# Transformer layers with stick-breaking and forgetting attention, pooling, and feed-forward blocks

A Trainium2 kernel in raw Bass, and a series of changes to it. Each change is traced through the code, then its result is given.

The kernel walks a list of phases (feed-forward, attention, pooling) over 16 meta tokens and 512 sequence tokens, streaming weights through a four-slot ring and splitting each into a high and a low part for the products. In the attention phase each of four head pairs takes eight steps: `scores` writes stick-breaking and forgetting logits to PSUM, ACT and DVE turn them into `weight` and `probs`, the Pool engine masks, and `values` accumulates into `o_main` and writes `o_first`. PE runs `scores` for the current step, `sticks` and `turn` one step behind, and `values` three steps behind, while most per-step buffers alternate on `g % 2`. SP stages the queries, keys and values of the next head pair by DMA into buffers indexed by `e`. Ordering between engines, and between dependent instructions of ACT or of DVE, comes from explicit semaphore counts, many of which grow with `c = STEPS * hp + g`.

## The inputs

The reference program's inputs, by name, type and shape:

~~~text
x: float32 [1, 512, 1024]
meta_tokens: float32 [16, 1024]
g_ffn1: float32 [2, 1024]
w_ffn1_in: float32 [2, 1024, 5632]
w_ffn1_out: float32 [2, 2816, 1024]
g_mix: float32 [2, 1024]
g_ffn2: float32 [2, 1024]
w_ffn2_in: float32 [2, 1024, 5632]
w_ffn2_out: float32 [2, 2816, 1024]
w_attn_in: float32 [1, 1024, 3080]
b_forget: float32 [1, 8]
w_attn_out: float32 [1, 1024, 1024]
w_pool: float32 [1, 4, 256, 256]
pool_scale: float32 [1, 1024]
g_final: float32 [1024]
~~~

## The kernel

This version passes the check below. Parts that the changes do not touch are left out, as marked.

~~~python
import concourse.bass as bass
from concourse import mybir
from contextlib import ExitStack
import numpy as np
F32 = mybir.dt.float32
F32R = mybir.dt.float32r
ACT = mybir.ActivationFunctionType
ALU = mybir.AluOpType
AXX = mybir.AxisListType.X
P = 128
D = 1024
DK = D // P
META = 16
SEQ = 512
T = META + SEQ
HALF = T // 2
FF = 2816
FT = FF // P
BLOCKS = [8, 8, 6]
HD = 64
NH = 8
SCALE = HD ** -0.5
WINDOWS = (2, 4, 8, 16)
EPS = 1e-6
RING = 4
UNIT = 8 * P
AHEAD = 2
QT = 5
MASKED = -3.0e38
BAND = P + max(WINDOWS) - 1
STEPS = 8
G_FFN1, G_MIX, G_FFN2, G_FINAL, G_POOL = (0, 1), (2, 3), (4, 5), 6, 7
class Phase:
    def __init__(self, kind, n0, t0, x0, s0, xg0, gain, which, layer, last, swapped):
        self.kind, self.n0, self.t0, self.x0, self.s0, self.xg0 = kind, n0, t0, x0, s0, xg0
        self.gain, self.which, self.layer, self.last, self.swapped = gain, which, layer, last, swapped
        self.blocks = []
def plan():
    out, n, t, x, s, xg = [], 0, 0, DK, 0, DK
    order = [("ffn", 0, 0, G_MIX[0]), ("attn", 0, 0, G_FFN2[0]), ("ffn", 1, 0, G_FFN1[1]),
             ("ffn", 0, 1, G_MIX[1]), ("pool", 0, 1, G_FFN2[1]), ("ffn", 1, 1, None)]
    swapped = False
    for at, (kind, which, layer, gain) in enumerate(order):
# ... lines 44 to 52 left out
        elif kind == "attn":
            n += 24 + DK
            swapped = not swapped
        else:
            n += 4
            swapped = not swapped
        x += DK
        s += 1
        xg += DK if gain is not None else 0
    return out, n
def trunk(nc, x, meta_tokens, g_ffn1, w_ffn1_in, w_ffn1_out, g_mix, g_ffn2, w_ffn2_in, w_ffn2_out,
          w_attn_in, b_forget, w_attn_out, w_pool, pool_scale, g_final, out):
    PHASES, UNITS = plan()
# ... lines 66 to 68 left out
    with ctx:
        def sb(name, shape, dt=F32, at=ctx):
            return at.enter_context(nc.sbuf_tensor(name, shape, dt))
        def sem(name):
            return ctx.enter_context(nc.semaphore(name))
# ... lines 74 to 118 left out
        head_v = [sb(f"head_v{i}", [P, 2, QT, HD], F32, late) for i in range(2)]
        stats = sb("stats", [P, 3, 4], F32, late)
        turned_p = [sb(f"turned_p{i}", [P, QT, P], F32, late) for i in range(2)]
        first_probs = sb("first_probs", [P, META], F32, late)
# ... lines 123 to 131 left out
        c_dram = nc.dram_tensor("c_dram", [2, NH, T], F32).ap()
        B = ((b0_hi, b0_lo), (b1_hi, b1_lo))
        psum = [ctx.enter_context(nc.psum_tensor(f"pair{i}", [P, 2, 512], F32)) for i in range(4)]
# ... lines 135 to 177 left out
        FINAL_X = PHASES[-1].x0
        def xg_base(ph):
            return ph.xg0
        (fg_landed, wf_split, fg_mm, fg_step, fg_act, c_stored, vt_turned, vt_even, vt_odd, aug_ones,
         z_done, abs_done, exp_done, ln_done, sp_done, sp_masked, sticks_done, w_done, w_masked, sb_pv,
         s_done, s_masked, max_done, p_exp, p_inv, p_done, p_turned, pt_out, fx_pv, stick_ready,
         o_hi, o_split, v_pad) = (sem(n) for n in (
             "fg_landed wf_split fg_mm fg_step fg_act c_stored vt_turned vt_even vt_odd aug_ones "
             "z_done abs_done exp_done ln_done sp_done sp_masked sticks_done w_done w_masked sb_pv "
             "s_done s_masked max_done p_exp p_inv p_done p_turned pt_out fx_pv stick_ready "
             "o_hi o_split v_pad").split())
        first_masked, first_max, first_exp, first_inv, first_p, first_zero, stick_tail = (sem(n) for n in (
# ... lines 190 to 193 left out
        def halves(ph_last):
            if ph_last:
                return [(0, 0, SEQ, META)]
            return [(0, 0, HALF, 0), (1, 0, HALF, HALF)]
        def pair_of(i, last=False):
            return psum[i][:, 0, :] if last else psum[i][:, :, 0:HALF]
        def tok(ap, last=False):
            return ap[:, META:T] if last else ap.rearrange("p (a b) -> p a b", a=2)
        def stick_tile(g):
            s = g % 4
            k0 = (3 - s) * P
            return k0, max(k0, META), T - max(k0, META)
        def stick_cols(g):
            return stick_tile(g)[2] + (2 * META if g % 4 == 0 else 0)
        def z_psum(g):
            return psum[0][:, g % 2, :]
        def fox_tile(g):
            return META + (g % 4) * P, 2 * META + P - META + (g % 4) * P
        def s_psum(g):
            return psum[1][:, 0, :] if g % 2 == 0 else psum[2][:, :, :].rearrange("p a b -> p (a b)")
        FIRST_S = 384
        FIRST_T = 2 * P
        o_main = psum[3]
        o_first = psum[1][:, 1, 0:2 * META].rearrange("p (a b) -> p a b", a=2)
        def count_ge(eng, sem_, count, apart=False):
            if isinstance(count, int) and count <= 0:
                return
            if apart:
                wait_apart(eng, sem_, count)
            else:
                eng.wait_ge(sem_, count)
        def steps(eng, step, drain):
            for g in range(STEPS):
                step(0, g, True)
            with eng.Fori(1, NH // 2) as hp:
                for g in range(STEPS):
                    step(hp, g, False)
            drain()
        def before(hp, g, lag, first):
            if g >= lag:
                return hp, g - lag
            return None if first else (hp - 1, g - lag + STEPS)
        def v_bank(r):
            bank = r + 3 if r < QT else 6 + (r + 1) % 2
            return psum[bank // 2][:, bank % 2, :]
        def v_turned_out(eng, r, copy):
            kind, jt = r // QT, r % QT
            _, kn = key_tile(jt)
            eng.wait_ge(vt_turned, r + 1)
            if jt == QT - 1:
                eng.wait_ge(v_pad, 1)
            copy(v_tok[0:kn, kind, jt, :], v_bank(r)[0:kn, :]).then_inc(vt_odd if r % 2 else vt_even, 1)
        def key_tile(jt):
            return jt * P, min(P, T - jt * P)
        def stage_heads(sp, ph):
            def stage_qk(hp, e):
                rows = slice(HD * e, HD * (e + 1))
                head = 2 * hp + e
                def put(dst, src):
                    sp.dma_start(dst, src).then_inc(staged[e], 16)
                put(sb_q[e][:, :], qkv[rows, bass.ds(hp, 1), :].rearrange("p a t -> p (a t)"))
                put(sb_k[e][:, 0:T], qkv[rows, bass.ds(hp + 4, 1), :].rearrange("p a t -> p (a t)"))
                put(fx_q[e][0:HD, :], qkv[rows, bass.ds(hp + 12, 1), :].rearrange("p a t -> p (a t)"))
                put(fx_k[e][0:HD, :], qkv[rows, bass.ds(hp + 16, 1), :].rearrange("p a t -> p (a t)"))
                put(fx_q[e][HD + 1:HD + 2, :], c_dram[0, bass.ds(head, 1), :])
                put(fx_k[e][HD:HD + 1, :], c_dram[1, bass.ds(head, 1), :])
            def stage_v(hp, e):
                for kind in range(2):
                    sp.dma_start(head_v[e][:, kind, :, :],
                                 v_tok[:, kind, :, bass.ds((2 * hp + e) * HD, HD)]).then_inc(staged_v[e], 16)
            sp.wait_ge(drained, ph.n0 + 20)
            sp.wait_ge(c_stored, 32)
            sp.wait_ge(aug_ones, 6)
            stage_qk(0, 0)
            stage_qk(0, 1)
            sp.wait_ge(vt_even, QT)
            sp.wait_ge(vt_odd, QT)
            stage_v(0, 0)
            stage_v(0, 1)
            with sp.Fori(1, 4) as hp:
                for e in range(2):
                    sp.wait_ge(s_done, STEPS * (hp - 1) + 4 * (e + 1))
                    stage_qk(hp, e)
                    sp.wait_ge(fx_pv, STEPS * (hp - 1) + 4 * (e + 1))
                    stage_v(hp, e)
        def o_tile(t, hp, kind):
            return t[:, bass.ds(hp + 4 * kind, 1), META:T].rearrange("p a t -> p (a t)")
        def o_firsts(t, hp):
            return t[:, :, :].rearrange("p (a b) t -> p a b t", a=2)[:, :, bass.ds(hp, 1), 0:META].rearrange(
                "p a b t -> p a (b t)")
        def attn_pe(pe, ph, product, sums, X, A):
            def group(i, first=False):
                for j in range(4):
                    if first and j == 3:
                        pe.wait_ge(root_ready, ph.s0 + 1)
                    if first and j == 2:
                        pe.wait_ge(fg_step, 1)
                    product(ph.n0 + 4 * i + j, j, DK, X, False, xg_ready if first and j == 0 else None, ph.xg0 - DK)
                    if first and j == 0:
                        sums(ph.s0, ph.x0, ph.n0, False)
                        pe.wait_ge(wf_split, 2)
                        for k in range(DK):
                            for w, v in ((wf_hi, 0), (wf_hi, 1), (wf_lo, 0)):
                                for e in range(2):
                                    mm = nc.tensor.matmul(psum[2][0:NH, e, 0:HALF], w[:, k, :],
                                                          X[v][:, k, e * HALF:(e + 1) * HALF],
                                                          start=(k == 0 and w is wf_hi and v == 0),
                                                          stop=(k == DK - 1 and w is wf_lo))
                        mm.then_inc(fg_mm, 1)
            group(0, True)
            with pe.Fori(1, 6) as i:
                group(i)
            def turn_v(r):
                kind, jt = r // QT, r % QT
# ... lines 308 to 318 left out
            def scores(hp, g):
                e, s, c = g // 4, g % 4, STEPS * hp + g
                k0, q0, nq = stick_tile(g)
                count_ge(pe, w_done, c - 1)
                if s == 0:
                    pe.wait_ge(staged[e], 96 * hp + 96)
                z = z_psum(g)
                mm = nc.tensor.matmul(z[:, 0:nq], sb_k[e][:, k0:k0 + P], sb_q[e][:, q0:T], start=True, stop=True)
                if s == 0:
                    nc.tensor.matmul(z[:, nq:nq + META], sb_k[e][:, SEQ:SEQ + P], sb_q[e][:, SEQ:T],
                                     start=False, stop=True, skip_group_check=True)
                    mm = nc.tensor.matmul(z[:, nq + META:nq + 2 * META], sb_k[e][:, 0:P], sb_q[e][:, 0:META],
                                          start=False, stop=True, skip_group_check=True)
                mm.then_inc(z_done, 1)
                q0, nk = fox_tile(g)
                count_ge(pe, pt_out, c - 1)
                sc = s_psum(g)
                for c0, c1 in ((0, min(nk, 512)), (512, nk)):
                    if c1 > c0:
                        mm = nc.tensor.matmul(sc[:, c0:c1], fx_q[e][:, q0:q0 + P], fx_k[e][:, c0:c1],
                                              start=True, stop=True)
                if s == 0:
                    mm = nc.tensor.matmul(sc[:, FIRST_S:FIRST_S + META], fx_q[e][:, 0:P], fx_k[e][:, 0:META],
                                          start=True, stop=True)
                mm.then_inc(s_done, 1)
            def sticks(hp, g):
                e, s, c = g // 4, g % 4, STEPS * hp + g
                k0, q0, nq = stick_tile(g)
                z = z_psum(g)
                pe.wait_ge(sp_masked, c + 1)
                if s > 0:
                    pe.wait_ge(stick_ready, c + 1)
                nc.tensor.matmul(z[:, 0:stick_cols(g)], neg_tri[:, :], softplus[g % 2][:, 0:stick_cols(g)],
                                 start=False, stop=True, skip_group_check=True)
                if s == 0:
                    later, c0 = softplus[g % 2][:, nq:nq + META], P
                else:
                    later, c0 = stick[:, k0 + P:T], k0 + P - q0
                nc.tensor.matmul(z[:, c0:nq], neg_ones[:, :], later, start=False, stop=True,
                                 skip_group_check=True).then_inc(sticks_done, 1)
            def turn(hp, g):
                e, s, c = g // 4, g % 4, STEPS * hp + g
                q0, nk = fox_tile(g)
                pe.wait_ge(p_done, c + 1)
                if s == 0:
                    pe.wait_ge(first_exp, 2 * hp + e + 1)
                sc = s_psum(g)
                for b in range(s + 2):
                    c1 = min(b * P + P, T)
                    mm = nc.tensor.transpose(sc[0:c1 - b * P, b * P:b * P + P], probs[g % 2][:, b * P:c1], ident[:, :])
                if s == 0:
                    pe.wait_ge(first_p, 2 * hp + e + 1)
                    mm = nc.tensor.transpose(sc[0:META, FIRST_T:FIRST_T + P], first_probs[:, :], ident[:, :])
                mm.then_inc(p_turned, 1)
            def values(hp, g):
                e, s, c = g // 4, g % 4, STEPS * hp + g
                k0, q0, nq = stick_tile(g)
                rows = slice(HD * e, HD * (e + 1))
                w = weight[g % 2]
                if g == 0:
                    count_ge(pe, o_split, 3 * hp)
                if s == 0:
                    pe.wait_ge(staged_v[e], 32 * hp + 32)
                pe.wait_ge(w_masked, c + 1)
                mm = nc.tensor.matmul(o_main[rows, 0, q0 - META:SEQ], head_v[e][:, 0, 3 - s, :], w[:, 0:nq],
                                      start=(s == 0), stop=True, skip_group_check=True)
                if s == 0:
                    nc.tensor.matmul(o_main[rows, 0, SEQ - META:SEQ], head_v[e][:, 0, QT - 1, :], w[:, nq:nq + META],
                                     start=False, stop=True, skip_group_check=True)
                    mm = nc.tensor.matmul(o_first[rows, 0, :], head_v[e][:, 0, 0, :], w[:, nq + META:nq + 2 * META],
                                          start=True, stop=True)
                mm.then_inc(sb_pv, 1)
                pe.wait_ge(pt_out, c + 1)
                q0, nk = fox_tile(g)
                for b in range(s + 2):
                    kb = min(P, nk - b * P)
                    mm = nc.tensor.matmul(o_main[rows, 1, q0 - META:q0 - META + P], head_v[e][0:kb, 1, b, :],
                                          turned_p[g % 2][0:kb, b, :], start=(b == 0), stop=(b == s + 1),
                                          skip_group_check=True)
                if s == 0:
                    mm = nc.tensor.matmul(o_first[rows, 1, :], head_v[e][0:META, 1, 0, :], first_turned[0:META, :],
                                          start=True, stop=True)
                mm.then_inc(fx_pv, 1)
            def pe_step(hp, g, first):
                v, t = before(hp, g, 3, first), before(hp, g, 1, first)
                if first and g == 1:
                    for r in range(QT, 2 * QT):
                        turn_v(r)
                    pe.wait_ge(vt_odd, 1)
                    pe.wait_ge(vt_even, 2)
                scores(hp, g)
                if t is not None:
                    sticks(*t)
                if v is not None and g != 3:
                    values(*v)
                if t is not None:
                    turn(*t)
                if g == 3:
                    if first:
                        pe.wait_ge(vt_even, QT)
                        pe.wait_ge(vt_odd, QT)
                    values(*v)
            def pe_drain():
                last = NH // 2 - 1
                values(last, 5)
                sticks(last, 7)
                turn(last, 7)
                values(last, 6)
                values(last, 7)
            steps(pe, pe_step, pe_drain)
            n1 = ph.n0 + 24
            pe.wait_ge(o_split, 3 * NH // 2)
            with pe.Fori(0, 2) as i:
                for j in range(4):
                    product(n1 + 4 * i + j, j, DK, X, False)
        def attn_act(act, ph, split, tail, root, X, A):
            act.wait_ge(fg_landed, 32)
            nc.scalar.activation(wf_hi[:, :, :], wf_raw[:, :, :], ACT.Copy).then_inc(wf_split, 1)
            for j in range(4):
                for ahead in splits_of(True, j):
                    split(ph.n0 + j + ahead, (j + ahead) % RING)
                if j == 0:
                    root(ph.s0, False)
            act.wait_ge(fg_step, 2)
            nc.scalar.activation(fg_abs, fg, ACT.Abs).then_inc(fg_act, 1)
            act.wait_ge(fg_act, 1)
            nc.scalar.activation(fg_abs, fg_abs, ACT.Exp, scale=-1.0).then_inc(fg_act, 1)
            act.wait_ge(fg_act, 2)
            nc.scalar.activation(fg_abs, fg_abs, ACT.Ln, bias=1.0).then_inc(fg_act, 1)
            with act.Fori(1, 6) as i:
                for j in range(4):
                    split(ph.n0 + 4 * i + j + AHEAD, (j + AHEAD) % RING)
            nc.scalar.preload_act_table_set("natural_log_exp_and_others")
            act.wait_ge(first_zero, 1)
            def copy(dst, src):
                return nc.scalar.activation(dst, src, ACT.Copy)
            for r in range(1, QT, 2):
                v_turned_out(act, r, copy)
            def act_step(hp, g, first):
                s, c = g % 4, STEPS * hp + g
                if g == 3 and not first:
                    o_upper(hp - 1)
                b = log1p[g % 2][:, 0:stick_cols(g)]
                act.wait_ge(z_done, c + 1)
                count_ge(act, sp_done, c - 1)
                nc.scalar.activation(b, z_psum(g)[:, 0:stick_cols(g)], ACT.Abs).then_inc(abs_done, 1)
                act.wait_ge(abs_done, c + 1)
                nc.scalar.activation(b, b, ACT.Exp, scale=-1.0).then_inc(exp_done, 1)
                act.wait_ge(exp_done, c + 1)
                nc.scalar.activation(b, b, ACT.Ln, bias=1.0).then_inc(ln_done, 1)
                t = before(hp, g, 1, first)
                if t is not None:
                    stick_weight(*t)
                q0, nk = fox_tile(g)
                act.wait_ge(max_done, c + 1)
                if s == 0:
                    act.wait_ge(first_max, 2 * hp + g // 4 + 1)
                count_ge(act, p_turned, c - 1)
                nc.scalar.activation(probs[g % 2][:, 0:nk], s_psum(g)[:, 0:nk], ACT.Exp, bias=stats[:, g % 2, 0:1],
                                     accum_out=stats[:, g % 2, 1:2]).then_inc(p_exp, 1)
                if s == 0:
                    nc.scalar.activation(first_probs[0:META, :], s_psum(g)[0:META, FIRST_S:FIRST_S + META], ACT.Exp,
                                         bias=stats[0:META, 2, 0:1], accum_out=stats[0:META, 2, 1:2]).then_inc(first_exp, 1)
                if first and g == 0:
                    for r in range(QT, 2 * QT, 2):
                        v_turned_out(act, r, copy)
            def stick_weight(hp, g):
                c = STEPS * hp + g
                act.wait_ge(sticks_done, c + 1)
                count_ge(act, sb_pv, c - 1)
                nc.scalar.activation(weight[g % 2][:, 0:stick_cols(g)], z_psum(g)[:, 0:stick_cols(g)],
                                     ACT.Exp).then_inc(w_done, 1)
            def o_upper(hp):
                wait_apart(act, fx_pv, STEPS * hp + STEPS)
                for kind in range(2):
                    nc.scalar.activation(o_tile(X[0], hp, kind), o_main[:, kind, :], ACT.Copy).then_inc(o_hi, 1)
                nc.scalar.activation(o_firsts(X[0], hp), o_first, ACT.Copy).then_inc(o_hi, 1)
            def act_drain():
                stick_weight(NH // 2 - 1, 7)
                o_upper(NH // 2 - 1)
            steps(act, act_step, act_drain)
            n1 = ph.n0 + 24
            nc.scalar.preload_act_table_set("sqrt_and_others")
            split(n1 + AHEAD, AHEAD)
            with act.Fori(0, 2) as i:
                for j in range(4):
                    n = n1 + 4 * i + j
                    split(n + AHEAD + 1, (j + AHEAD + 1) % RING)
                    wait_apart(act, drained, n + 1)
                    tail(4 * i + j, ph.x0 + 4 * i + j, A, ph.gain, 0)
        def attn_dve(dve, ph, split, tail, inverse, X, A):
            dve.wait_ge(wf_split, 1)
            nc.vector.tensor_tensor(wf_lo[:, :, :], wf_raw[:, :, :], wf_hi[:, :, :], ALU.subtract).then_inc(wf_split, 1)
            def group(i, first=False):
                for j in range(4):
                    n = ph.n0 + 4 * i + j
                    for ahead in splits_of(first, j):
# ... lines 516 to 526 left out
                    if first and j == 0:
                        dve.wait_ge(fg_step, 1)
                        nc.vector.tensor_scalar(fg, fg, bf_col[:, 0:1], None, ALU.add).then_inc(fg_step, 1)
                        nc.vector.memset(fg_one, 1.0).then_inc(fg_step, 1)
            group(0, True)
            dve.wait_ge(fg_act, 3)
            dve.wait_ge(fg_step, 3)
            nc.vector.scalar_tensor_tensor(fg, fg, 0.0, fg_abs, ALU.min, ALU.subtract).then_inc(fg_step, 1)
            dve.wait_ge(fg_step, 4)
            nc.vector.tensor_tensor_scan(fg_sum, fg_one, fg, 0.0, ALU.mult, ALU.add).then_inc(fg_step, 1)
            dve.wait_ge(fg_step, 5)
            nc.vector.tensor_scalar(fg_neg, fg_sum, -1.0, None, ALU.mult).then_inc(fg_step, 1)
            with dve.Fori(1, 6) as i:
                group(i)
            for r in range(0, QT, 2):
                v_turned_out(dve, r, nc.vector.tensor_copy)
            def dve_step(hp, g, first):
                e, s, c = g // 4, g % 4, STEPS * hp + g
                if g == 3 and not first:
                    o_lower(hp - 1)
                q0, nk = fox_tile(g)
                sc = s_psum(g)
                dve.wait_ge(s_done, c + 1)
                diag = sc[:, q0:q0 + P]
                nc.vector.tensor_tensor(diag, diag, causal[:, :], ALU.add).then_inc(s_masked, 1)
                if s == 0:
                    diag = sc[0:META, FIRST_S:FIRST_S + META]
                    nc.vector.tensor_tensor(diag, diag, causal[0:META, 0:META], ALU.add).then_inc(first_masked, 1)
                dve.wait_ge(s_masked, c + 1)
                nc.vector.tensor_reduce(stats[:, g % 2, 0:1], sc[:, 0:nk], AXX, ALU.max, negate=True).then_inc(max_done, 1)
                if s == 0:
                    dve.wait_ge(first_masked, 2 * hp + e + 1)
                    nc.vector.tensor_reduce(stats[0:META, 2, 0:1], diag, AXX, ALU.max, negate=True).then_inc(first_max, 1)
                w = stick_cols(g)
                dve.wait_ge(ln_done, c + 1)
                nc.vector.scalar_tensor_tensor(softplus[g % 2][:, 0:w], z_psum(g)[:, 0:w], 0.0, log1p[g % 2][:, 0:w],
                                               ALU.max, ALU.add).then_inc(sp_done, 1)
                if s > 0:
                    _, q1, nq = stick_tile(g - 1)
                    count_ge(dve, sticks_done, c)
                    dve.wait_ge(sp_masked, c)
                    dve.wait_ge(stick_ready, c)
                    if s == 1:
                        nc.vector.tensor_tensor(stick[:, SEQ:T], stick[:, SEQ:T], softplus[(g - 1) % 2][:, nq:nq + META],
                                                ALU.add).then_inc(stick_tail, 1)
                        dve.wait_ge(stick_tail, 2 * hp + e + 1)
                    nc.vector.tensor_tensor(stick[:, q1:T], stick[:, q1:T], softplus[(g - 1) % 2][:, 0:nq],
                                            ALU.add).then_inc(stick_ready, 1)
                t = before(hp, g, 1, first)
                if t is not None:
                    fox_turned(*t)
                dve.wait_ge(p_exp, c + 1)
                nc.vector.reciprocal(stats[:, g % 2, 2:3], stats[:, g % 2, 1:2]).then_inc(p_inv, 1)
                dve.wait_ge(p_inv, c + 1)
                p = probs[g % 2][:, 0:nk]
                nc.vector.tensor_scalar(p, p, stats[:, g % 2, 2:3], None, ALU.mult).then_inc(p_done, 1)
                if s == 0:
                    dve.wait_ge(first_exp, 2 * hp + e + 1)
                    nc.vector.reciprocal(stats[0:META, 2, 2:3], stats[0:META, 2, 1:2]).then_inc(first_inv, 1)
                    dve.wait_ge(first_inv, 2 * hp + e + 1)
                    nc.vector.tensor_scalar(first_probs[0:META, :], first_probs[0:META, :], stats[0:META, 2, 2:3], None,
                                            ALU.mult).then_inc(first_p, 1)
                if first and g == 0:
                    for r in range(QT + 1, 2 * QT, 2):
                        v_turned_out(dve, r, nc.vector.tensor_copy)
            def fox_turned(hp, g):
                s, c = g % 4, STEPS * hp + g
                dve.wait_ge(p_turned, c + 1)
                count_ge(dve, fx_pv, c - 1)
                src = s_psum(g)
                if s == 0:
# ... lines 598 to 603 left out
            def o_lower(hp):
                for kind in range(2):
                    dve.wait_ge(o_hi, 3 * hp + kind + 1)
                    nc.vector.tensor_tensor(o_tile(X[1], hp, kind), o_main[:, kind, :], o_tile(X[0], hp, kind),
                                            ALU.subtract).then_inc(o_split, 1)
                dve.wait_ge(o_hi, 3 * hp + 3)
                nc.vector.tensor_tensor(o_firsts(X[1], hp), o_first, o_firsts(X[0], hp), ALU.subtract).then_inc(o_split, 1)
            def dve_drain():
                fox_turned(NH // 2 - 1, 7)
                o_lower(NH // 2 - 1)
# ... lines 614 to 629 left out
        def wait_apart(eng, sem_, count):
            if not isinstance(count, int):
                count = eng.to_reg(count)
            eng.wait_ge(consts, 8)
            eng.wait_ge(sem_, count)
        def splits_of(first, j):
            return [[3, 4], [4], [], []][j] if first else [AHEAD]
        def z_pair(a):
            return (a + 1) % 4
        @block.sync
        def _(sp):
            def fetch_x(c):
                cols = slice(c * 2 * P, (c + 1) * 2 * P)
                sp.dma_start(x_in[:, :, cols], x[0, :, cols].rearrange("(a p) d -> p a d", p=P)).then_inc(x_landed[c], 16)
            fetch_x(0)
            sp.dma_start(meta_in[:, :], meta_tokens).then_inc(meta_landed, 16)
            def strip(w, r0, nk, c0, width=P):
                return w[r0:r0 + nk * P, bass.ds(c0, width)].rearrange("(k p) c -> p k c", p=P)
            def dst(j, nk, width=P):
                return raw[j][:, 0:nk * width].rearrange("p (k c) -> p k c", c=width)
            def fetch_to(n, j, nk, src, width=P):
                if not isinstance(n, int) or n >= RING:
                    sp.wait_ge(lo_ready, n - RING + 1)
                sp.dma_start(dst(j, nk, width), src).then_inc(landed[j], 16)
            for ph in PHASES:
                if ph.kind == "ffn":
                    wi, wo = w_in[ph.which][ph.layer], w_out[ph.which][ph.layer]
                    for n0, t0, f0, nf in ph.blocks:
                        def in_group(i):
                            for j in range(4):
                                if isinstance(i, int) and n0 == 0 and j == 3:
                                    for c in range(1, 4):
                                        fetch_x(c)
                                c = (f0 + 2 * i + j // 2) * P + (j % 2) * FF
                                fetch_to(n0 + 4 * i + j, j, DK, strip(wi, 0, DK, c))
                        in_group(0)
                        with sp.Fori(1, nf // 2) as i:
                            in_group(i)
                        with sp.Fori(0, 2) as i:
                            for j in range(4):
                                fetch_to(n0 + 2 * nf + 4 * i + j, j, nf,
                                         strip(wo, f0 * P, nf, (4 * i + j) * P))
                elif ph.kind == "attn":
                    sp.dma_start(wf_raw[:, :, :], w_attn_in[0, :, 6 * SEQ:6 * SEQ + NH].rearrange("(k p) c -> p k c", p=P))\
                      .then_inc(fg_landed, 16)
                    sp.dma_start(bf_col[:, :], b_forget.rearrange("l h -> h l")).then_inc(fg_landed, 16)
                    with sp.Fori(0, 6) as i:
                        for j in range(4):
                            fetch_to(ph.n0 + 4 * i + j, j, DK, strip(w_attn_in[0], 0, DK, (4 * i + j) * P))
                    for i in range(2):
                        for j in range(4):
                            fetch_to(ph.n0 + 24 + 4 * i + j, j, DK, strip(w_attn_out[0], 0, DK, (4 * i + j) * P))
                        if i == 0:
                            stage_heads(sp, ph)
                else:
                    for j in range(4):
                        fetch_to(ph.n0 + j, j, 2, w_pool[0, j].rearrange("(k p) c -> p k c", p=P), 2 * P)
            for t in range(SEQ // P):
                for half, done in ((0, y_first), (1, y_second)):
                    cols = slice(half * 512, (half + 1) * 512)
                    sp.wait_ge(done, t + 1)
                    sp.dma_start(out[0, t * P:(t + 1) * P, cols], y_out[:, t, cols]).then_inc(y_stored, 16)
            sp.wait_ge(y_stored, 32 * (SEQ // P))
        def land_wait(eng, n, j):
            eng.wait_ge(landed[j], (n - j) * (16 // RING) + 16)
        @block.scalar
        def _(act):
# ... lines 697 to 701 left out
            def split(n, j):
                if isinstance(n, int) and n >= UNITS:
                    return
                land_wait(act, n, j)
                if not isinstance(n, int) or n >= RING:
                    act.wait_ge(unit_done, n - RING + 1)
                nc.scalar.activation(w_hi[j][:, :], raw[j][:, :], ACT.Copy).then_inc(hi_ready, 1)
            def tail(m, x1, X, gain, lo):
                v = h[:, m, lo:T]
                if gain is not None:
                    nc.scalar.activation(X[0][:, m, lo:T], v, ACT.Copy,
                                         scale=gains[:, gain * DK + m:gain * DK + m + 1] if isinstance(m, int)
# ... lines 714 to 719 left out
            def root(s, last):
                act.wait_ge(sums_done, s + 1)
                lo = META if last else 0
                nc.scalar.activation(tok(sq[:, :], last), pair_of(3, last), ACT.Sqrt, scale=1.0 / D,
                                     bias=eps_col[:, 0:1]).then_inc(root_ready, 1)
            act.wait_ge(consts, 8)
            nc.scalar.preload_act_table_set("sqrt_and_others")
# ... lines 727 to 735 left out
            for ph in PHASES:
                X, A = B[ph.swapped], B[not ph.swapped]
# ... lines 738 to 778 left out
                else:
                    split(ph.n0 + 3, 3)
                    act.wait_ge(sums_done, ph.s0 + 1)
                    nc.scalar.activation(root_col[:, 0:4], psum[0][:, 0, 0:4], ACT.Sqrt, scale=1.0 / D, bias=eps_col[:, 0:1])
                    nc.scalar.activation(root_col[0:META, 4:5], psum[0][0:META, 0, 4:5], ACT.Sqrt, scale=1.0 / D,
                                         bias=eps_col[0:META, 0:1]).then_inc(root_ready, 1)
                    act.wait_ge(rinv_ready, ph.s0 + 1)
                    for a in range(QT):
# ... lines 787 to 804 left out
            nc.scalar.activation(root_col[:, 0:4], psum[3][:, 1, 0:4], ACT.Sqrt, scale=1.0 / D,
                                 bias=eps_col[:, 0:1]).then_inc(root_ready, 1)
            act.wait_ge(rinv_ready, len(PHASES) + 1)
            for t in range(SEQ // P):
# ... lines 809 to 811 left out
        def _(dve):
            def split(n, j):
                if isinstance(n, int) and n >= UNITS:
                    return
                dve.wait_ge(hi_ready, n + 1)
                nc.vector.tensor_tensor(w_lo[j][:, :], raw[j][:, :], w_hi[j][:, :], ALU.subtract).then_inc(lo_ready, 1)
            def tail_gained(m, xg1, X, gain, lo):
                if gain is not None:
                    dve.wait_ge(xg_hi_ready, xg1 + 1)
                    g = gains[:, gain * DK + m:gain * DK + m + 1] if isinstance(m, int) else gains[:, bass.ds(m + gain * DK, 1)]
                    nc.vector.scalar_tensor_tensor(X[1][:, m, lo:T], h[:, m, lo:T], g, X[0][:, m, lo:T],
                                                   ALU.mult, ALU.subtract).then_inc(xg_ready, 1)
            def tail_sum(x1, lo):
                dve.wait_ge(sq_ready, x1 + 1)
                dve.wait_ge(sq_added, x1)
                nc.vector.tensor_tensor(sumsq[:, lo:T], sumsq[:, lo:T], sq[:, lo:T], ALU.add).then_inc(sq_added, 1)
            def tail(m, x1, xg1, X, gain, lo):
                tail_gained(m, xg1, X, gain, lo)
                tail_sum(x1, lo)
            def inverse(s, last):
                dve.wait_ge(root_ready, s + 1)
                lo = META if last else 0
                nc.vector.reciprocal(rinv[:, lo:T], sq[:, lo:T]).then_inc(rinv_ready, 1)
                nc.vector.memset(sumsq[:, :], 0.0).then_inc(zeroed, 1)
                dve.wait_ge(rinv_ready, s + 1)
                dve.wait_ge(zeroed, s + 2)
# ... lines 838 to 844 left out
            def evacuate_x(m):
                dve.wait_ge(turned, m + 1)
                nc.vector.tensor_copy(h[:, m, META:T], psum[3][:, m % 2, :]).then_inc(x_drained, 1)
# ... lines 848 to 864 left out
            for ph in PHASES:
                X, A = B[ph.swapped], B[not ph.swapped]
                lo = META if ph.last else 0
                if ph.kind == "ffn":
                    for b, (n0, t0, f0, nf) in enumerate(ph.blocks):
# ... lines 870 to 899 left out
                        def out_group(i):
                            for j in range(4):
                                n = n1 + 4 * i + j
                                m = 4 * i + j
                                if not final:
                                    split(n + AHEAD, (j + AHEAD) % RING)
                                elif j == 3:
# ... lines 907 to 924 left out
                else:
                    split(ph.n0 + 3, 3)
                    dve.wait_ge(root_ready, ph.s0 + 1)
                    nc.vector.reciprocal(rinv_col[:, 0:4], root_col[:, 0:4])
                    nc.vector.reciprocal(rinv_col[0:META, 4:5], root_col[0:META, 4:5]).then_inc(rinv_ready, 1)
                    nc.vector.memset(sumsq[:, :], 0.0).then_inc(zeroed, 1)
                    dve.wait_ge(rinv_ready, ph.s0 + 1)
                    for a in range(QT):
# ... lines 933 to 937 left out
                        nc.vector.tensor_scalar(z_tok[0:kn, a, 512:D], psum[z_pair(a)][0:kn, 1, :],
                                                rinv_col[0:kn, a:a + 1], None, ALU.mult).then_inc(z_second, 1)
                    for ahead in range(4, 7):
                        split(ph.n0 + ahead, ahead % RING)
                    dve.wait_ge(zeroed, ph.s0 + 2)
                    def add_pooled(m):
                        dve.wait_ge(pool_done, m + 1)
                        nc.vector.scalar_tensor_tensor(
                            h[:, m, META:T], psum[m // 2][:, m % 2, :], gains[:, G_POOL * DK + m:G_POOL * DK + m + 1],
                            h[:, m, META:T], ALU.mult, ALU.add).then_inc(drained if m % 2 else pool_added, 1)
# ... lines 948 to 957 left out
            dve.wait_ge(root_ready, len(PHASES) + 1)
            nc.vector.reciprocal(rinv_col[:, 0:4], root_col[:, 0:4]).then_inc(rinv_ready, 1)
            dve.wait_ge(rinv_ready, len(PHASES) + 1)
            for t in range(SEQ // P):
# ... lines 962 to 965 left out
        def _(pe):
            def product(n, j, nk, rhs, last, ready=None, ready0=0):
                pe.wait_ge(lo_ready, n + 1)
                if not isinstance(n, int) or n >= RING:
# ... lines 970 to 981 left out
            def turn_y(m, tiles, bank):
                pe.wait_ge(scaled, m + 1)
                for a in tiles:
                    mm = nc.tensor.transpose(psum[a][:, bank, (m % 4) * P:(m % 4 + 1) * P],
                                             y_gained[:, m * SEQ + a * P:m * SEQ + (a + 1) * P], ident[:, :])
                    if m % 4 == 3:
                        mm.then_inc(y_turned, 1)
# ... lines 989 to 1046 left out
            def sums(s, x1, n, last):
                pe.wait_ge(sq_added, x1)
                if n > 0:
                    pe.wait_ge(drained, n)
                for bank, c0, cols, t0 in halves(last):
                    mm = nc.tensor.matmul(psum[3][:, bank, c0:c0 + cols], ones[:, :], sumsq[:, t0:t0 + cols],
                                          start=True, stop=True)
                mm.then_inc(sums_done, 1)
            pe.wait_ge(consts, 8)
            pe.wait_ge(consts2, 1)
            def turn_x(m):
                if m % 2 == 0:
                    pe.wait_ge(x_landed[m // 2], 16)
                if m >= 2:
                    pe.wait_ge(x_drained, m - 1)
                for a in range(SEQ // P):
                    mm = nc.tensor.transpose(psum[3][:, m % 2, a * P:(a + 1) * P], x_in[:, a, m * P:(m + 1) * P], ident[:, :])
                mm.then_inc(turned, 1)
# ... lines 1065 to 1099 left out
            for ph in PHASES:
                X, A = B[ph.swapped], B[not ph.swapped]
                if ph.kind == "ffn":
                    for b, (n0, t0, f0, nf) in enumerate(ph.blocks):
                        def in_group(i, first=False):
                            if first:
                                first_three(ph, X)
                                pe.wait_ge(root_ready, ph.s0 + 1)
                            for j in range(3 if first else 0, 4):
                                product(n0 + 4 * i + j, j, DK, X, ph.last)
# ... lines 1110 to 1138 left out
        def _(pool):
# ... lines 1140 to 1153 left out
            for ph in PHASES:
# ... lines 1155 to 1179 left out
                def weight_mask(hp, g):
                    wait_apart(pool, w_done, STEPS * hp + g + 1)
                    mask(weight[g % 2], g, w_masked)
                def pool_step_(hp, g, first):
                    wait_apart(pool, sp_done, STEPS * hp + g + 1)
                    mask(softplus[g % 2], g, sp_masked)
                    t = before(hp, g, 1, first)
                    if t is not None:
                        weight_mask(*t)
                    if g % 4 == 0:
                        if first and g == 0:
                            pool.wait_ge(vt_turned, 2 * QT)
                        else:
                            wait_apart(pool, sticks_done, STEPS * hp + g)
                        nc.gpsimd.memset(stick, 0.0).then_inc(stick_ready, 1)
                steps(pool, pool_step_, lambda: weight_mask(NH // 2 - 1, 7))
# ... lines 1196 to 1208 left out
_INS = ["x", "meta_tokens", "g_ffn1", "w_ffn1_in", "w_ffn1_out", "g_mix", "g_ffn2", "w_ffn2_in", "w_ffn2_out",
        "w_attn_in", "b_forget", "w_attn_out", "w_pool", "pool_scale", "g_final"]
def kernel(**inputs):
# ... lines 1212 to 1215 left out
    for name in _INS:
        a = np.ascontiguousarray(inputs[name])
        arrays[f"in_{name}"] = a
        args.append(nc.dram_tensor(f"in_{name}", a.shape, mybir.dt.from_np(a.dtype), kind="ExternalInput").ap())
    out = nc.dram_tensor("out_y", (1, SEQ, D), F32, kind="ExternalOutput").ap()
# ... lines 1221 to 1224 left out
~~~

## The check

Each version is built for the chip and then run in the instruction-level simulator with its race detector on. The run must end, and the outputs must be finite and agree with the reference within bounds. A version can fail by a data race (a PSUM bank conflict among them), a semaphore race, a deadlock, NaN or inf, wrong values, a read of memory that it has not written, or a refusal by the build. The simulator fills memory that was never written with NaN and refuses most reads of bytes that still belong to an earlier tile.

## Change 1, to the kernel above

~~~diff
--- before.py
+++ after.py
@@ -409,10 +409,9 @@
                 scores(hp, g)
                 if t is not None:
                     sticks(*t)
+                    turn(*t)
                 if v is not None and g != 3:
                     values(*v)
-                if t is not None:
-                    turn(*t)
                 if g == 3:
                     if first:
                         pe.wait_ge(vt_even, QT)
~~~

The change moves the `turn` call in `pe_step` to directly after `sticks`, ahead of the `values` call made when `g` is not 3. Two things are to be checked: whether the `p_done` count awaited in `turn` can arrive without the `values` call that now follows it, and whether `fox_turned` writes `turned_p` only after the earlier `values` has read that buffer.

Number the steps n. `turn` in step n awaits `p_done` n, from DVE step n - 1. `sticks`, issued just before, has awaited `sp_masked` n, so that DVE step is past its softplus. Still ahead of `p_done` are `fox_turned` for index n - 2, asking `p_turned` for n - 1 and `fx_pv` for n - 3, and `p_exp` n, whose `stick_weight` asks `sb_pv` for n - 3. PE step n - 1 ran `turn` for index n - 2 and `values` for index n - 4, which meets all three. The call now behind `turn` has index n - 3 and only lifts the counts to n - 2, so `p_done` arrives without it.

`turned_p` has two slots chosen by `g % 2`, and `STEPS` is 8, so indices c and c - 2 share one. `fox_turned` waits on `count_ge(dve, fx_pv, c - 1)`, which includes `values` for c - 2. `fx_pv` rises on that call's last matmul, and the Trainium skill ("TensorE: Matmul & The Clock Gate") states that matmuls finish in program order. The slot has been read, wherever `turn` stands.

Verdict: it passes the check.

Result: the version passed the check.

## Change 2, on top of change 1

~~~diff
--- before.py
+++ after.py
@@ -556,6 +556,8 @@
                 if s == 0:
                     dve.wait_ge(first_masked, 2 * hp + e + 1)
                     nc.vector.tensor_reduce(stats[0:META, 2, 0:1], diag, AXX, ALU.max, negate=True).then_inc(first_max, 1)
+                dve.wait_ge(p_exp, c + 1)
+                nc.vector.reciprocal(stats[:, g % 2, 2:3], stats[:, g % 2, 1:2]).then_inc(p_inv, 1)
                 w = stick_cols(g)
                 dve.wait_ge(ln_done, c + 1)
                 nc.vector.scalar_tensor_tensor(softplus[g % 2][:, 0:w], z_psum(g)[:, 0:w], 0.0, log1p[g % 2][:, 0:w],
~~~

The change adds to `dve_step`, before the `softplus` computation, a wait on `p_exp` and a `reciprocal` into `stats` that increments `p_inv`, keeping the later wait and `reciprocal`. Two things are to be checked: whether `p_exp` can reach `c + 1` before this step's `sp_done` increment, and whether the `p_inv` wait covers every write of the `stats` column that scales `probs`.

The `Exp` raising `p_exp` to `c + 1` stands behind `max_done` at `c + 1`, raised above the new wait, `p_turned` at `c - 1`, from an earlier PE step, and `stick_weight`. That call needs `sticks_done` at `c`, and `sticks` needs `sp_masked` at `c`, from the previous step's softplus. It also needs `sb_pv` at `c - 2`, from a `values` call behind a `turn` whose `p_done` at `c` is the previous step's too. `act_step` asks `sp_done` only for `c - 1`. `p_exp` arrives first, and no circle closes.

At step 0 the added `reciprocal` writes `stats[:, 0, 2:3]` and raises `p_inv` to 1. DVE then waits on `ln_done` and on `p_exp` at 1, already met, and the kept `reciprocal` writes the same column. No `p_inv` wait stands between them, so the two writes are unordered: a data race on `stats`. Next, `dve.wait_ge(p_inv, c + 1)` passes on the first write alone, leaving the `tensor_scalar` read unordered too, but later in the queue. Both writes hold the reciprocal of one unchanged sum, so a chip would store the same number; the check's rule is what breaks.

Verdict: it fails with a data race.

Result: the version failed with a data race.

~~~text
RaceCondition: Single-core race (core 0)
WRITE(stats) without proper synchronization with prior op WRITE(stats) which is DVE instruction #293, but this WRITE is only synchronized with DVE instructions through #292.
Prior Instruction I-4931 : DVE Reciprocal wait:S[p_exp]>=1 out=[dt.float32@stats_set+2:[[12, 128], [1, 1]]] in=[dt.float32@stats_set+1:[[12, 128], [1, 1]]]  update:S[p_inv]++1
Current Instruction I-4935 : DVE Reciprocal wait:S[p_exp]>=1 out=[dt.float32@stats_set+2:[[12, 128], [1, 1]]] in=[dt.float32@stats_set+1:[[12, 128], [1, 1]]]  update:S[p_inv]++1
~~~

## Change 3, to the kernel above

~~~diff
--- before.py
+++ after.py
@@ -272,9 +272,8 @@
             stage_v(0, 1)
             with sp.Fori(1, 4) as hp:
                 for e in range(2):
-                    sp.wait_ge(s_done, STEPS * (hp - 1) + 4 * (e + 1))
+                    sp.wait_ge(fx_pv, STEPS * (hp - 1) + 4 * (e + 1))
                     stage_qk(hp, e)
-                    sp.wait_ge(fx_pv, STEPS * (hp - 1) + 4 * (e + 1))
                     stage_v(hp, e)
         def o_tile(t, hp, kind):
             return t[:, bass.ds(hp + 4 * kind, 1), META:T].rearrange("p a t -> p (a t)")
~~~

The change replaces the `s_done` wait before `stage_qk` in the `stage_heads` loop with the `fx_pv` wait that stood before `stage_v`, so one wait precedes both. Two things are to be checked: whether each `fx_pv` count is reached before `scores` blocks on the `staged[e]` count it releases, and whether that count implies that all reads of `sb_q`, `sb_k`, `fx_q` and `fx_k` being overwritten have finished.

`values` adds one to `fx_pv` per step, three steps behind `scores`. For `hp` 1 the loop asks for 4 and then 8. `values(0, 3)` makes 4 in step (0, 6), while `scores(1, 0)` first asks `staged[0]` for 192 in step (1, 0). `values(0, 7)` makes 8 in step (1, 2), and no call up to that step asks pair 1's staging for more than `staged[0]`, while `scores(1, 4)` asks `staged[1]` for 192 in step (1, 4). Each further pair adds 8 to the `fx_pv` count asked for and to the count made. Every count is reached before PE blocks on what it releases.

The last reader of `sb_q[e]`, `sb_k[e]`, `fx_q[e]` and `fx_k[e]` for pair `hp - 1` is `scores(hp - 1, 4e + 3)`. The awaited count `STEPS * (hp - 1) + 4 * (e + 1)` is raised by the last matmul of `values(hp - 1, 4e + 3)`, three steps later on the same queue. The Trainium skill ("TensorE: Matmul & The Clock Gate") states that matmuls complete in program order. Those reads have therefore ended, and `stage_v` still follows the `fx_pv` wait that protects `head_v`.

Verdict: it passes the check.

Result: the version passed the check.
